# A change to a kernel

A Trainium2 kernel in Tile. Each change is traced through the code before it is run; then its result is given, and at the end why.

## The inputs

From the reference program:

~~~python
D_MODEL = 1024
BATCH = 1
SEQ = 256
DEPTH = 2
N_HEADS_A = 8
HEAD_DIM_A = 64
D_A = N_HEADS_A * HEAD_DIM_A
ATTN_PATTERNS = ((128, 1), (512, 4), (2048, 16))
ATTN_BLOCK = 128
NUM_BUCKETS = 32
MAX_DISTANCE = 2048
N_HEADS_M = 4
HEAD_DIM_M = 128
D_M = N_HEADS_M * HEAD_DIM_M
CONV_K = 4
MLSTM_CHUNK = 128
P_IN = 3 * D_A + 2 * D_M
D_FF = 2816
N_EXPERTS = 8
TOP_K = 2
D_FF_E = 3584
N_DENSE = (DEPTH + 1) // 2
N_MOE = DEPTH // 2
ALPHA = (2.0 * DEPTH) ** 0.25
BETA = (8.0 * DEPTH) ** -0.25
LN_EPS = 1e-5
CONV_CH = D_MODEL // 4
CONV_WIDTH = 31
MOBA_HEADS = 4
MOBA_HEAD_DIM = D_MODEL // 16
MOBA_WIDTH = MOBA_HEADS * MOBA_HEAD_DIM
MOBA_BLOCK = 256
MOBA_TOPK = 3
MOBA_Q_CHUNK = 64
GLA_HEADS = 4
GLA_WIDTH = D_MODEL // 2
GLA_DV = GLA_WIDTH // GLA_HEADS
GLA_DK = GLA_DV // 2
GLA_GATE_RANK = 16
GLA_TAU = 16.0
GLA_CHUNK = 32
MIX_WIDTH = CONV_CH + MOBA_WIDTH + GLA_WIDTH
FFN_CONV_WIDTH = 3
NORM_EPS = 1e-6
NEG_INF = -1e30
COL_A = 2 * CONV_CH
COL_B = 3 * MOBA_WIDTH
def setup_inputs(seed=0):
    out = dict(first_inputs(seed))
    for name, value in second_inputs(seed + 1).items():
        if name != "x":
            out[name + "_2"] = value
    return out
def setup_inputs(seed=0):
    import zlib
    import numpy as np
    out = dict(_drawn_inputs(seed))
    spreads = {}
    factors = {'b_gate': 8.0,
     'conv_b': 2.947,
     'm_norm_g': 6.485,
     'router_b': 7.921,
     'conv_b_2': 2.705,
     'conv_ln_b_2': 6.216,
     'gla_gate_b_2': 2.734,
     'ffn_conv_b_2': 3.057}
    for name, (base, spread) in spreads.items():
        noise = np.random.default_rng([zlib.crc32(name.encode()), seed]).standard_normal(out[name].shape)
        drawn = base * np.exp(spread * noise) if base else spread * noise
        out[name] = __import__('jax').numpy.asarray(drawn.astype(out[name].dtype))
    for name, factor in factors.items():
        out[name] = (out[name] * factor).astype(out[name].dtype)
    return out
~~~

## The kernel

This version passes the check below. Parts that the changes do not touch are left out, as marked.

~~~python
import math
from contextlib import ExitStack
import numpy as np
import concourse.bass as bass
import concourse.tile as tile
from concourse import mybir
F32 = mybir.dt.float32
F32R = mybir.dt.float32r
I32 = mybir.dt.int32
U32 = mybir.dt.uint32
AF = mybir.ActivationFunctionType
OP = mybir.AluOpType
AX = mybir.AxisListType
P = 128
D = 1024
KD = D // P
T = 256
TB = T // P
DEPTH = 2
D_A = 512
H_A, HD_A = 8, 64
H_M, HD_M = 4, 128
N_BUCKETS, MAX_DIST = 32, 2048
PATTERNS = ((128, 1), (512, 4), (2048, 16))
D_FF = 2816
N_E, D_E = 8, 3584
SLOTS = 128
ALPHA = (2.0 * DEPTH) ** 0.25
LN_EPS = 1e-5
NORM_EPS = 1e-6
# ... lines 31 to 37 stand in the diff
        nc = self.nc
        pool = lambda name, **k: ctx.enter_context(tc.tile_pool(name=name, **k))
        self.cp = pool("const", bufs=1)
        self.xp = pool("x", bufs=1)
        self.wp = pool("w", bufs=3)
        self.sp = pool("small", bufs=2)
        self.pm = pool("mm", bufs=4, space=bass.MemoryType.PSUM)
# ... lines 45 to 54 stand in the diff
        nc.vector.memset(self.ones, 1.0)
    def mm(self):
        return self.pm.tile([P, 512], F32, name="mm")
    def tp(self):
        return self.pt.tile([P, 512], F32, name="tp")
    def split(self, hi, lo, src):
        self.nc.scalar.copy(hi, src)
        self.nc.vector.tensor_sub(lo, src, hi.bitcast(F32))
    def weights(self, src, kb, n):
        raw = self.wp.tile([P, WCOLS], F32, name="raw", bufs=4)
        hi = self.wp.tile([P, WCOLS], F32R, name="whi")
        lo = self.wp.tile([P, WCOLS], F32R, name="wlo")
        view = lambda t: t[:, :kb * n].rearrange("p (k n) -> p k n", n=n)
        self.nc.sync.dma_start(view(raw), src.rearrange("(k p) n -> p k n", p=P))
        self.split(hi[:, :kb * n], lo[:, :kb * n], raw[:, :kb * n])
        return view(hi), view(lo)
    def mul3(self, out, lhs, rhs, start, stop):
        mm = self.nc.tensor.matmul
        mm(out, lhs[0], rhs[0], start=start, stop=False)
        mm(out, lhs[0], rhs[1], start=False, stop=False)
        mm(out, lhs[1], rhs[0], start=False, stop=stop)
    def gemm_t(self, w, xT, done, n=256):
        K, N = w.shape
        kb = K // P
        xh, xl = xT
        for c in range(0, N, n):
            wh, wl = self.weights(w[:, c:c + n], kb, n)
            for f in range(0, n // P, 2):
                bank = self.mm().rearrange("p (f t) -> p f t", t=T)
                for j in range(2):
                    s = slice((f + j) * P, (f + j + 1) * P)
                    for k in range(kb):
# ... lines 87 to 109 stand in the diff
        bank = self.tp()
        for j in range(4):
            self.nc.tensor.transpose(bank[:, j * P:(j + 1) * P], src[:, j * P:(j + 1) * P], self.ident)
        v = bank.rearrange("p (j t) -> p j t", t=P)
        t = slice(b * P, (b + 1) * P)
        self.split(xT[0][:, k0:k0 + 4, t], xT[1][:, k0:k0 + 4, t], v)
# ... lines 116 to 120 left out
    def row_bcast(self, pool, name, src, n, tag=None):
        t = pool.tile([P, n], F32, name=name, tag=tag or name)
        self.nc.gpsimd.dma_start(t, bass.AP(tensor=src.tensor, offset=src.offset, ap=[[0, P], [1, n]]))
        return t
    def columns(self, pool, name, rows):
        n = sum(r.shape[0] for r in rows)
        out = pool.tile([P, n], F32, name=name)
        flat = []
        for r in rows:
            flat += [(r, i) for i in range(r.shape[0])]
        for c0 in range(0, n, P):
            part = flat[c0:c0 + P]
            m = len(part)
            raw = self.sp.tile([P, P], F32, name="rows")
            i = 0
            while i < m:
                r, r0 = part[i]
                j = i
                while j < m and part[j][0] is r:
                    j += 1
                self.nc.gpsimd.dma_start(raw[i:j], r[r0:r0 + j - i])
                i = j
            bank = self.tp()
            self.nc.tensor.transpose(bank[:, :m], raw[:m], self.ident[:m, :m])
            self.nc.vector.tensor_copy(out[:, c0:c0 + m], bank[:, :m])
        return out
    def first_xT(self):
        xT = self.new_xT()
        for b in range(TB):
            for k in range(0, KD, 4):
                self.transposed(xT, k, b, self.X[:, b, k * P:(k + 4) * P])
        return xT
    def layer_norm(self, G, B, b, xT=None):
        nc, X = self.nc, self.X
# ... lines 155 to 167 left out
    def rms(self, G, b, out, xT=None):
        nc, X = self.nc, self.X
# ... lines 170 to 173 left out
        for j in range(2):
            s = slice(j * 512, (j + 1) * 512)
            nc.vector.scalar_tensor_tensor(out[:, s], X[:, b, s], rs, G[:, s], op0=OP.mult, op1=OP.mult)
            if xT is not None:
                self.transposed(xT, 4 * j, b, out[:, s])
    def residual(self, ps, b, alpha):
        for j in range(2):
            s = slice(j * 512, (j + 1) * 512)
            if alpha == 1.0:
                self.nc.vector.tensor_add(self.X[:, b, s], self.X[:, b, s], ps[b][j])
# ... lines 184 to 206 stand in the diff
            nc.scalar.copy(self.Tb[:, h:h + 2].rearrange("p h k -> p (h k)"), bank)
    def softmax_head(self, pool, qT, kT, off, blk, bias):
        nc = self.nc
        r = slice(off, off + 64)
# ... lines 211 to 217 stand in the diff
        nc.vector.tensor_reduce(mn[:, 0:1], p[:, 0:128], axis=AX.X, op=OP.min)
        nc.vector.tensor_reduce(mn[:, 1:2], p[:, 128:384], axis=AX.X, op=OP.min)
        return p, mn
# ... lines 221 to 228 stand in the diff
        for j in range(3):
            nc.tensor.transpose(bank[:, j * P:(j + 1) * P], p[:, j * P:(j + 1) * P], self.ident)
        pT = pool.tile([P, 3, P], F32, name="att_pT", bufs=2)
        nc.scalar.copy(pT.rearrange("p j q -> p (j q)"), bank[:, :384])
        return pT
    def dilated(self, pool, qT, kT, v, yT):
        nc = self.nc
        Y = None
        for h in range(H_A):
            blk, off = h // 2, (h % 2) * 64
            p, mn = self.softmax_head(pool, qT, kT, off, blk, self.Tb[:, h])
            den = pool.tile([P, 2], F32, name="att_den", bufs=3)
# ... lines 241 to 243 left out
            nc.vector.tensor_scalar(p[:, 128:384], p[:, 128:384], den[:, 1:2], None, op0=OP.mult)
            pT = self.transpose_p(pool, p)
            if h % 4 == 0:
                Y = self.tp().rearrange("p (b t) -> p b t", t=T)
# ... lines 248 to 250 left out
            nc.tensor.matmul(y[:, 128:256], vh(0), pT[:, 1], start=True, stop=False)
            nc.tensor.matmul(y[:, 128:256], vh(1), pT[:, 2], start=False, stop=True)
# ... lines 253 to 271 stand in the diff
            for j in range(1, 4):
# ... lines 273 to 279 stand in the diff
            dst = vT if s == 2 else qk[:, s]
            for h in range(0, H_M, 2):
                bank = self.tp()
                for j in range(2):
                    src = xm[:, h + j, 3:3 + T] if s == 2 else xc[:, h + j]
                    nc.tensor.matmul(bank[:, j * T:(j + 1) * T], wm[:, s, h + j], src, start=True, stop=True)
                nc.scalar.copy(dst[:, h:h + 2].rearrange("p h t -> p (h t)"), bank)
        v1 = pool.tile([P, TB, H_M, HD_M + 1], F32, name="v1")
        nc.vector.memset(v1[:, :, :, HD_M:], 1.0)
# ... lines 289 to 297 left out
        kt = pool.tile([P, H_M, P], F32, name="kw")
        nc.scalar.copy(kt.rearrange("p h d -> p (h d)"), ktok)
        gp = self.tp()
        for b in range(TB):
            t = slice(b * P, (b + 1) * P)
            for i in range(12):
                src = vT[:, i - 8, t] if i >= 8 else qk[:, i // 4, i % 4, t]
# ... lines 305 to 316 left out
        nc.scalar.activation(er, er, AF.Exp, scale=-1.0)
        nc.scalar.activation(er, er, AF.Ln, bias=1.0)
# ... lines 319 to 327 left out
        nc.scalar.activation(er, er, AF.Exp, scale=-1.0)
# ... lines 329 to 335 left out
        Dx = pool.tile([P, TB, H_M, P], F32, name="t4c")
        for b in range(TB):
            t = slice(b * P, (b + 1) * P)
            bank = self.tp()
            for h in range(H_M):
                o = bank[:, h * P:(h + 1) * P]
                sel = self.sel4[:, h]
# ... lines 343 to 354 left out
        for h in range(0, H_M, 2):
            bank = self.tp()
            for j in range(2):
                nc.tensor.matmul(bank[:, j * 256:j * 256 + HD_M + 1], kt[:, h + j], v1[:, 0, h + j], start=True, stop=True)
            nc.scalar.copy(C[:, h:h + 2], bank.rearrange("p (j e) -> p j e", e=256)[:, :, :HD_M + 1])
        st = pool.tile([P, TB, H_M, P], F32, name="t4a")
        for b in range(TB):
            t = slice(b * P, (b + 1) * P)
            bank = self.tp()
            for h in range(H_M):
# ... lines 365 to 371 stand in the diff
            den = pool.tile([P, H_M], F32, name="m_den", bufs=2)
            mv = pool.tile([P, H_M, 2], F32, name="m_mv", bufs=2)
            for h in range(0, H_M, 2):
                bank = self.tp().rearrange("p (j e) -> p j e", e=256)
                banks.append(bank)
                for j in range(2):
                    o = bank[:, j, :HD_M + 1]
# ... lines 379 to 389 left out
            nc.vector.tensor_mul(var, mv[:, :, 1], den)
            nc.vector.tensor_mul(var, var, den)
            rs = pool.tile([P, H_M], F32, name="m_rs", bufs=2)
            self.rsqrt(rs, var, LN_EPS)
            nc.vector.tensor_mul(rs, rs, den)
            for h in range(H_M):
                nc.vector.tensor_scalar(ym[:, b, h], banks[h // 2][:, h % 2, :HD_M], mv[:, h, 0:1], rs[:, h:h + 1],
                                        op0=OP.subtract, op1=OP.mult)
            y = ym[:, b].rearrange("p h e -> p (h e)")
# ... lines 399 to 441 stand in the diff
                    g = gates[i][:, f:f + 2]
                    nc.vector.tensor_mul(g, g, bank)
                    if i:
                        g0 = gates[0][:, f:f + 2]
                        nc.vector.tensor_add(g0, g0, g)
                        self.split(mT[0][:, f:f + 2], mT[1][:, f:f + 2], g0)
# ... lines 448 to 454 stand in the diff
                self.layer_norm(G, B, b, xT)
        return xT
    def ffn(self, xT):
        nc, a, tc = self.nc, self.a, self.tc
# ... lines 459 to 466 stand in the diff
                self.gemm_t(w13[:, f * P:(f + 2) * P], xT, lambda _, bank: nc.scalar.activation(s, bank, AF.Silu))
                def out(_, bank):
# ... lines 469 to 502 stand in the diff
            nc.vector.max(top, lg)
            ix = pool.tile([P, 8], U32, name="r_ix", bufs=2)
# ... lines 505 to 510 left out
            nc.scalar.activation(e, e, AF.Exp)
# ... lines 512 to 531 left out
        most = pool.tile([1, 8], I32, name="r_most")
# ... lines 533 to 543 left out
        bank = self.tp()
# ... lines 545 to 552 left out
        xg = (pool.tile([P, KD, 2, SLOTS], F32R, name="xgh"), pool.tile([P, KD, 2, SLOTS], F32R, name="xgl"))
# ... lines 554 to 567 left out
    def expert(self, pool, e, pl, plT, xg, gate, hook, alpha):
# ... lines 569 to 576 left out
        hT = []
        def up(c):
            bank = self.mm()
            for k0 in range(0, KD, 4):
                wh, wl = self.weights(w13[k0 * P:(k0 + 4) * P, c:c + 512], 4, 512)
                for k in range(4):
                    kk = k0 + k
# ... lines 584 to 599 left out
        ps = [self.mm(), self.mm()]
        nk = D_E // P
        for k0 in range(0, nk, 2):
            wh, wl = self.weights(w2[k0 * P:(k0 + 2) * P], 2, D)
# ... lines 604 to 609 left out
        for n in range(2):
# ... lines 611 to 614 left out
            nc.scalar.mul(y, ps[n], gs)
            self.split(yh, yl, y)
            for b in range(TB):
                out = self.tp()
                t = slice(b * P, (b + 1) * P)
                nc.tensor.matmul(out, plT[:, j, t], yh, start=True, stop=False)
                nc.tensor.matmul(out, plT[:, j, t], yl, start=False, stop=True)
                if alpha != 1.0:
                    nc.vector.scalar_tensor_tensor(self.X[:, b, s], self.X[:, b, s], alpha, out,
# ... lines 624 to 630 stand in the diff
            state[pair] = pl, plT, self.gather(pool, pl, Xs)
        prepare(0)
        for e in range(N_E):
# ... lines 634 to 649 stand in the diff
                nc.vector.tensor_scalar(rank2, rank, -float(SLOTS), None, op0=OP.add)
# ... lines 651 to 657 stand in the diff
        acc = pool.tile([P, 2, T], F32, name="cf_acc")
        for c in range(2):
            nc.vector.tensor_scalar(acc[:, c], hp[:, c, 0:T], cw(0, c), prm[:, o + c:o + c + 1], op0=OP.mult, op1=OP.add)
# ... lines 661 to 666 stand in the diff
                i = (b * 2 + c) * P
                nc.tensor.transpose(tk[:, i:i + P], acc[:, c, b * P:(b + 1) * P], self.ident)
        xn = pool.tile([P, TB, 2 * P], F32, name="cf_xn")
        for b in range(TB):
            src = tk[:, b * 256:(b + 1) * 256]
            s6 = pool.tile([P, 6], F32, name="cf_s6", bufs=2)
            mv = pool.tile([P, 2], F32, name="cf_mv", bufs=2)
            rs = pool.tile([P, 1], F32, name="cf_rs", bufs=2)
            nc.vector.bn_stats(s6, src)
            nc.vector.bn_aggr(mv, s6)
            self.rsqrt(rs, mv[:, 1:2], LN_EPS)
            nc.vector.tensor_scalar(xn[:, b], src, mv[:, 0:1], rs, op0=OP.subtract, op1=OP.mult)
        bk = self.tp()
        for c in range(2):
# ... lines 681 to 689 stand in the diff
        den = pool.tile([P, 4, TB], F32, name="mb_den")
        O = self.tp().rearrange("p (b h e) -> p b h e", b=TB, h=4)
        for h in range(4):
            p, mn = self.softmax_head(pool, qT, kT, (h % 2) * 64, h // 2, self.causal)
            self.exp_head(p, mn, den[:, h])
# ... lines 695 to 716 left out
        bank = self.tp()
# ... lines 718 to 722 left out
    def gla(self, pool, qk, v, gtok, gw, prm, rg, yT):
        nc = self.nc
        o = 2 * CONV_W
        bank = self.tp()
        for b in range(TB):
            nc.tensor.transpose(bank[:16, b * P:(b + 1) * P], gtok[:, b], self.ident)
        gT = pool.tile([16, T], F32, name="g_gT")
        nc.vector.tensor_copy(gT, bank[:16, :T])
        bank = self.tp()
        for c in range(2):
            nc.tensor.matmul(bank[:, c * T:(c + 1) * T], gw[:, c * P:(c + 1) * P], gT, start=True, stop=True)
        xb = pool.tile([P, 2 * T], F32, name="g_xb")
        for c in range(2):
            nc.scalar.activation(xb[:, c * T:(c + 1) * T], bank[:, c * T:(c + 1) * T], AF.Identity,
# ... lines 737 to 743 stand in the diff
        nc.vector.tensor_tensor_scan(Gc, self.rst32, ax, 0.0, op0=OP.mult, op1=OP.add)
        G3 = Gc.rearrange("p (c i) -> p c i", i=CHUNK)
# ... lines 746 to 748 left out
        nc.scalar.activation(eGf, Gc, AF.Exp, scale=1.0 / 16)
        nc.vector.tensor_sub(ax.rearrange("p (c i) -> p c i", i=CHUNK), G3[:, :, CHUNK - 1:].to_broadcast([P, nch, CHUNK]), G3)
        nc.scalar.activation(Gc, Gc, AF.Exp, scale=-1.0 / 16)
        nc.scalar.activation(ax, ax, AF.Exp, scale=1.0 / 16)
# ... lines 753 to 758 left out
        bank = self.tp()
# ... lines 760 to 768 left out
        for r in range(P // CHUNK):
            rows = slice(r * CHUNK, (r + 1) * CHUNK)
# ... lines 771 to 784 left out
        for hh in range(2):
# ... lines 786 to 809 left out
            for b in range(TB):
                for c in range(2):
                    s = slice((2 * c + hh) * P, (2 * c + hh + 1) * P)
                    i = b * 2 + c
                    nc.vector.scalar_tensor_tensor(yc[:, b, s], O[:, i * P:(i + 1) * P], rs[:, i:i + 1], rg[:, b, s],
                                                   op0=OP.mult, op1=OP.mult)
        for b in range(TB):
# ... lines 817 to 839 stand in the diff
            def conv_in(f, bank):
                if f == 0:
# ... lines 842 to 858 stand in the diff
            ps = self.gemm(w[:, 1792:2304], hT)
# ... lines 860 to 891 stand in the diff
                    c = lambda i: prm[:, i * 44 + f + j:i * 44 + f + j + 1]
                    nc.scalar.activation(y[:, j], bank[:, j], AF.Identity, bias=c(3), scale=c(2))
                    nc.vector.scalar_tensor_tensor(y[:, j, 1:], bank[:, j, :T - 1], c(1), y[:, j, 1:], op0=OP.mult, op1=OP.add)
                    nc.vector.scalar_tensor_tensor(y[:, j, 2:], bank[:, j, :T - 2], c(0), y[:, j, 2:], op0=OP.mult, op1=OP.add)
            for f in range(0, nb, 2):
                s = pool.tile([P, 2, T], F32, name="sil", bufs=2)
                g = pool.tile([P, 2, T], F32, name="gat", bufs=2)
                def up(_, bank):
                    conv(f, bank, s)
                    nc.scalar.activation(s, s, AF.Silu)
                def out(_, bank):
                    conv(nb + f, bank, g)
                    nc.vector.tensor_mul(s, s, g)
# ... lines 905 to 911 stand in the diff
        nc, a = self.nc, self.a
        self.lmask = pool.tile([P, P], F32, name="lmask")
        nc.gpsimd.dma_start(self.lmask, a["c_lmask"])
        self.sel4 = pool.tile([4, 4, P], F32, name="sel4")
        nc.gpsimd.dma_start(self.sel4, a["c_sel4"])
        self.rst128 = pool.tile([4, T], F32, name="rst128")
# ... lines 918 to 925 stand in the diff
        nc.vector.memset(self.rst32, 1.0)
        nc.vector.memset(self.rst32[:, 0:2 * T:CHUNK], 0.0)
        self.gmask = pool.tile([P, 4 * P], U32, name="gmask")
# ... lines 929 to 934 stand in the diff
        self.dram = self.ctx.enter_context(tc.tile_pool(name="dram", bufs=1, space=bass.MemoryType.DRAM))
        def dump():
# ... lines 937 to 970 stand in the diff
            for b in range(TB):
                self.rms(G, b, y[:, b])
                nc.sync.dma_start(o[:, b], y[:, b])
def constants():
    f = np.float32
    ident = np.eye(P, dtype=f)
# ... lines 977 to 986 left out
    hot = np.zeros((N_BUCKETS + 1, 384), f)
    ok = n > 0
    hot[bucket[ok], i[ok]] = 1.0
    hot[N_BUCKETS] = np.where(ok, np.log(np.maximum(n, 1)), -BIG)
# ... lines 991 to 1028 left out
~~~

## The check

Each version is built for the chip and then run in the instruction-level simulator with its race detector on. The run must end, and the outputs must be finite and agree with the reference within bounds. A version can fail by a data race, a semaphore race, a deadlock, NaN or inf, wrong values, a read of memory that it has not written, or a refusal by the build. The simulator fills memory that was never written with NaN and refuses most reads of bytes that still belong to an earlier tile. Tile gives a tile its slot at its first write; tiles of one tag take their slots in the order in which the code first writes them, while other ready work may be reordered; a deadlock over slots is found when the kernel is built.

## Change 1, to the kernel above

~~~diff
--- before.py
+++ after.py
@@ -31,7 +31,7 @@
 CONV_W = 31
 CHUNK = 32
 BIG = 1e30
-WCOLS = 2112
+WCOLS = 2048
 class Net:
     def __init__(self, ctx, tc, a):
         self.tc, self.nc, self.a, self.ctx = tc, tc.nc, a, ctx
@@ -45,10 +45,12 @@
         self.pt = pool("tp", bufs=4, space=bass.MemoryType.PSUM)
         self.X = self.xp.tile([P, TB, D], F32, name="X")
         x = a["x"].rearrange("o (b p) d -> p (o b) d", p=P)
-        for b in range(TB):
-            nc.sync.dma_start(self.X[:, b], x[:, b])
         self.ident = self.cp.tile([P, P], F32, name="ident")
-        nc.sync.dma_start(self.ident, a["c_ident"])
+        nc.gpsimd.dma_start(self.ident, a["c_ident"])
+        for b in range(TB):
+            for j in range(2):
+                s = slice(j * 512, (j + 1) * 512)
+                nc.sync.dma_start(self.X[:, b, s], x[:, b, s])
         self.nhalf = self.cp.tile([P, 8], F32, name="nhalf")
         nc.vector.memset(self.nhalf, -0.5)
         self.ones = self.cp.tile([P, P], F32, name="ones")
@@ -87,23 +89,29 @@
                         self.mul3(bank[:, j], (wh[:, k, s], wl[:, k, s]),
                                   (xh[:, k], xl[:, k]), k == 0, k == kb - 1)
                 done(c // P + f, bank)
-    def gemm(self, w, xT, kb=4, n=512, order=None):
+    def gemm(self, w, xT, kb=4, n=512, order=None, tail=2):
         K, N = w.shape
         xh, xl = xT
         nn = N // n
         ps = [[self.mm()[:, :n] for _ in range(nn)] for _ in range(TB)]
         steps = order or list(range(K // P // kb))
-        for i, k0 in enumerate(steps):
-            wh, wl = self.weights(w[k0 * kb * P:(k0 + 1) * kb * P, :], kb, N)
+        groups = [[i] for i in range(len(steps) - tail)] + [list(range(len(steps) - tail, len(steps)))]
+        for group in groups:
+            ws = [self.weights(w[steps[i] * kb * P:(steps[i] + 1) * kb * P, :], kb, N) for i in group]
             for b in range(TB):
                 t = slice(b * P, (b + 1) * P)
-                for k in range(kb):
-                    kk = k0 * kb + k
-                    for j in range(nn):
-                        s = slice(j * n, (j + 1) * n)
-                        self.mul3(ps[b][j], (xh[:, kk, t], xl[:, kk, t]), (wh[:, k, s], wl[:, k, s]),
-                                  i == 0 and k == 0, i == len(steps) - 1 and k == kb - 1)
+                for i, (wh, wl) in zip(group, ws):
+                    for k in range(kb):
+                        kk = steps[i] * kb + k
+                        for j in range(nn):
+                            s = slice(j * n, (j + 1) * n)
+                            self.mul3(ps[b][j], (xh[:, kk, t], xl[:, kk, t]), (wh[:, k, s], wl[:, k, s]),
+                                      i == 0 and k == 0, i == len(steps) - 1 and k == kb - 1)
         return ps
+    def act(self, *args, **kw):
+        i = self.nc.scalar.activation(*args, **kw)
+        self.last_act = i
+        return i
     def new_xT(self):
         return (self.xp.tile([P, KD, T], F32R, name="xh"), self.xp.tile([P, KD, T], F32R, name="xl"))
     def transposed(self, xT, k0, b, src):
@@ -184,23 +192,26 @@
             else:
                 self.nc.vector.scalar_tensor_tensor(self.X[:, b, s], self.X[:, b, s], alpha, ps[b][j],
                                                     op0=OP.mult, op1=OP.add)
-    def bias_table(self, pool):
+    def bias_rows(self, pool):
         nc, a = self.nc, self.a
         rb = pool.tile([N_BUCKETS + 1, H_A], F32, name="rb")
         nc.vector.memset(rb, 1.0)
         nc.gpsimd.dma_start(rb[:N_BUCKETS], a["rel_bias"])
-        hot = pool.tile([N_BUCKETS + 1, 384], F32, name="hot")
+        hot = pool.tile([N_BUCKETS + 1, 384], F32, name="hot", tag="att_p", bufs=2)
         nc.gpsimd.dma_start(hot, a["c_bucket"])
-        J = pool.tile([P, P], F32, name="J")
+        J = pool.tile([P, P], F32, name="J", tag="att_pT", bufs=2)
         nc.gpsimd.dma_start(J, a["c_flip"])
         bank = self.tp()
         nc.tensor.matmul(bank[:H_A, :384], rb, hot, start=True, stop=True)
-        row = pool.tile([H_A, 384], F32, name="row")
+        row = pool.tile([H_A, 384], F32, name="row", tag="att_p", bufs=2)
         nc.vector.tensor_scalar(row, bank[:H_A, :384], -1.0, None, op0=OP.mult)
         dr = self.dram.tile([H_A, 384], F32, name="rowd")
         nc.gpsimd.dma_start(dr, row)
-        hank = pool.tile([P, H_A, T], F32, name="hank")
+        hank = pool.tile([P, H_A, T], F32, name="hank", tag="gate_a")
         nc.gpsimd.dma_start(hank, bass.AP(tensor=dr.tensor, offset=dr.offset, ap=[[1, P], [384, H_A], [1, T]]))
+        return J, hank
+    def bias_table(self, J, hank):
+        nc = self.nc
         for h in range(0, H_A, 2):
             bank = self.tp()
             nc.tensor.matmul(bank, J, hank[:, h:h + 2].rearrange("p h k -> p (h k)"), start=True, stop=True)
@@ -211,7 +222,7 @@
         S = self.tp()
         nc.tensor.matmul(S[:, 0:128], qT[r, blk, 0:128], kT[r, blk, 0:128], start=True, stop=True)
         nc.tensor.matmul(S[:, 128:384], qT[r, blk, 128:256], kT[r, blk, 0:256], start=True, stop=True)
-        p = pool.tile([P, 384], F32, name="att_p", bufs=3)
+        p = pool.tile([P, 384], F32, name="att_p", bufs=2)
         nc.vector.tensor_add(p[:, 0:128], S[:, 0:128], bias[:, 128:256])
         nc.vector.tensor_add(p[:, 128:384], S[:, 128:384], bias)
         mn = pool.tile([P, 2], F32, name="att_mn", bufs=3)
@@ -221,8 +232,8 @@
     def exp_head(self, p, mn, den):
         nc = self.nc
         nc.scalar.activation(p[:, 0:128], p[:, 0:128], AF.Exp, bias=mn[:, 0:1], scale=-1.0, accum_out=den[:, 0:1])
-        nc.scalar.activation(p[:, 128:384], p[:, 128:384], AF.Exp, bias=mn[:, 1:2], scale=-1.0,
-                             accum_out=den[:, 1:2])
+        self.last_exp = nc.scalar.activation(p[:, 128:384], p[:, 128:384], AF.Exp, bias=mn[:, 1:2], scale=-1.0,
+                                             accum_out=den[:, 1:2])
     def transpose_p(self, pool, p):
         nc = self.nc
         bank = self.tp()
@@ -253,19 +264,12 @@
             if h % 4 == 3:
                 s = slice(blk - 1, blk + 1)
                 self.split(yT[0][:, s], yT[1][:, s], Y)
-    def mlstm(self, pool, l, xm, prm, zg):
-        nc, a = self.nc, self.a
+    def mlstm(self, pool, par, xm, zg):
+        nc = self.nc
         scale = HD_M ** -0.5
+        prm = par["prm"]
         cw = lambda j, h: prm[:, 16 + j * 4 + h:17 + j * 4 + h]
-        wm = pool.tile([P, 3, H_M, P], F32, name="wm")
-        for s in range(2):
-            nc.gpsimd.dma_start(wm[:, s], a["w_qk_m"][l, s].rearrange("h d e -> d h e"))
-        nc.gpsimd.dma_start(wm[:, 2], a["w_v_m"][l].rearrange("h d e -> d h e"))
-        wif = pool.tile([P, 12, 8], F32, name="wif")
-        nc.gpsimd.dma_start(wif, a["w_if"][l].rearrange("(b p) e -> p b e", p=P))
-        bif = pool.tile([P, 8], F32, name="bif")
-        bsrc = a["b_if"][l]
-        nc.gpsimd.dma_start(bif, bass.AP(tensor=bsrc.tensor, offset=bsrc.offset, ap=[[0, P], [1, 8]]))
+        wm, wif, bif = par["wm"], par["wif"], par["bif"]
         xc = pool.tile([P, H_M, T], F32, name="t4a")
         for h in range(H_M):
             nc.vector.tensor_scalar(xc[:, h], xm[:, h, 0:T], cw(0, h), prm[:, 32 + h:33 + h], op0=OP.mult, op1=OP.add)
@@ -273,7 +277,11 @@
                 nc.vector.scalar_tensor_tensor(xc[:, h], xm[:, h, j:j + T], cw(j, h), xc[:, h],
                                                op0=OP.mult, op1=OP.add)
         xcf = xc.rearrange("p h t -> p (h t)")
-        nc.scalar.activation(xcf, xcf, AF.Silu)
+        sg = pool.tile([P, H_M * T], F32, name="sg", tag="t4b")
+        last = self.act(sg, xcf, AF.Sigmoid)
+        nc.vector.tensor_mul(xcf, xcf, sg)
+        with self.tc.issue_after(last.ins):
+            nc.scalar.preload_act_table_set("natural_log_exp_and_others")
         qk = pool.tile([P, 2, H_M, T], F32, name="mqk")
         vT = pool.tile([P, H_M, T], F32, name="vT", tag="t4b")
         for s in range(3):
@@ -365,7 +373,7 @@
                 nc.tensor.matmul(bank[:, h * P:(h + 1) * P], qk[:, 1, h, t], qk[:, 0, h, t], start=True, stop=True)
             nc.vector.scalar_tensor_tensor(st[:, b].rearrange("p h t -> p (h t)"), bank, scale,
                                            Dx[:, b].rearrange("p h t -> p (h t)"), op0=OP.mult, op1=OP.mult)
-        ym = pool.tile([P, TB, H_M, HD_M], F32, name="ym", tag="wm")
+        ym = pool.tile([P, TB, H_M, HD_M], F32, name="ym")
         yT = (pool.tile([P, 4, T], F32R, name="ymh", tag="xm"), pool.tile([P, 4, T], F32R, name="yml", tag="t4b"))
         for b in range(TB):
             banks = []
@@ -399,43 +407,64 @@
             nc.vector.tensor_mul(y, y, zg[:, b])
             self.transposed(yT, 0, b, y)
         return yT
-    def mixer(self, l, xT):
+    def mixer_params(self, l):
+        nc, a, pool = self.nc, self.a, self.b1p
+        rows = lambda t: t.rearrange("(r c) -> r c", c=P)
+        par = {"prm": self.columns(pool, "prm", [rows(a["b_gate"][l]),
+                                                 a["conv_w"][l].rearrange("j (b c) -> (j b) c", c=P),
+                                                 rows(a["conv_b"][l])])}
+        wm = par["wm"] = pool.tile([P, 3, H_M, P], F32, name="wm")
+        for s in range(2):
+            nc.gpsimd.dma_start(wm[:, s], a["w_qk_m"][l, s].rearrange("h d e -> d h e"))
+        nc.gpsimd.dma_start(wm[:, 2], a["w_v_m"][l].rearrange("h d e -> d h e"))
+        wif = par["wif"] = pool.tile([P, 12, 8], F32, name="wif")
+        nc.gpsimd.dma_start(wif, a["w_if"][l].rearrange("(b p) e -> p b e", p=P))
+        par["bif"] = self.row_bcast(pool, "bif", a["b_if"][l], 8)
+        return par
+    def mixer(self, l, xT, par):
         nc, a, tc = self.nc, self.a, self.tc
         w_in = a["w_in"][l]
-        rows = lambda t: t.rearrange("(r c) -> r c", c=P)
+        if par is None:
+            par = self.mixer_params(l)
+        prm = par["prm"]
         with tc.tile_pool(name=f"mix{l}", bufs=1) as pool:
-            prm = self.columns(pool, "prm", [rows(a["b_gate"][l]),
-                                             a["conv_w"][l].rearrange("j (b c) -> (j b) c", c=P),
-                                             rows(a["conv_b"][l])])
+            zg = pool.tile([P, TB, D_A], F32, name="zg")
+            mg = self.row_bcast(pool, "m_g", a["m_norm_g"][l], D_A, tag="t4c")
+            ps = self.gemm(w_in[:, 2048:2560], xT)
+            for b in range(TB):
+                self.act(zg[:, b], ps[b][0], AF.Sigmoid)
+                nc.vector.tensor_mul(zg[:, b], zg[:, b], mg)
             xm = pool.tile([P, H_M, 3 + T], F32, name="xm")
             nc.vector.memset(xm[:, :, 0:3], 0.0)
             self.gemm_t(w_in[:, 1536:2048], xT,
                         lambda f, bank: nc.scalar.copy(xm[:, f:f + 2, 3:3 + T], bank))
+            if l == 0:
+                J, hank = self.bias_rows(pool)
             qT = pool.tile([P, 4, T], F32, name="a_q")
             kT = pool.tile([P, 4, T], F32, name="a_k")
             v = pool.tile([P, TB, D_A], F32, name="a_v")
-            zg = pool.tile([P, TB, D_A], F32, name="zg")
-            mg = self.row_bcast(pool, "m_g", a["m_norm_g"][l], D_A, tag="t4c")
             yaT = (pool.tile([P, 4, T], F32R, name="yah"), pool.tile([P, 4, T], F32R, name="yal"))
-            ps = self.gemm(w_in[:, 2048:2560], xT)
-            for b in range(TB):
-                nc.scalar.activation(zg[:, b], ps[b][0], AF.Sigmoid)
-                nc.vector.tensor_mul(zg[:, b], zg[:, b], mg)
-            ymT = self.mlstm(pool, l, xm, prm, zg)
+            ymT = self.mlstm(pool, par, xm, zg)
             self.gemm_t(w_in[:, 0:512], xT, lambda f, bank: nc.scalar.mul(qT[:, f:f + 2], bank, -(HD_A ** -0.5)))
             self.gemm_t(w_in[:, 512:1024], xT, lambda f, bank: nc.scalar.copy(kT[:, f:f + 2], bank))
             ps = self.gemm(w_in[:, 1024:1536], xT)
             for b in range(TB):
                 nc.scalar.copy(v[:, b], ps[b][0])
+            if l == 0:
+                self.bias_table(J, hank)
             self.dilated(pool, qT, kT, v, yaT)
             gates = (pool.tile([P, 8, T], F32, name="gate_a"), pool.tile([P, 8, T], F32, name="gate_m", tag="mqk"))
             def gate_out(f, bank):
                 for j in range(2):
-                    nc.scalar.activation(gates[f // 8][:, f % 8 + j], bank[:, j], AF.Sigmoid,
+                    nc.scalar.activation(gates[f // 8][:, f % 8 + j], bank[:, j], AF.Identity,
                                          bias=prm[:, f + j:f + j + 1])
             self.gemm_t(a["w_gate"][l], xT, gate_out)
             G = self.row_bcast(pool, "G", a["ln_g"][l, 0], D, tag="a_q")
             B = self.row_bcast(pool, "B", a["ln_b"][l, 0], D, tag="a_k")
+            with tc.issue_after(self.last_exp.ins):
+                for g in gates:
+                    for f in range(0, 8, 4):
+                        nc.scalar.activation(g[:, f:f + 4], g[:, f:f + 4], AF.Sigmoid)
             mT = self.new_xT()
             def branch(i):
                 def out(f, bank):
@@ -448,7 +477,7 @@
                 return out
             self.gemm_t(a["w_br_a"][l], yaT, branch(0), n=512)
             self.gemm_t(a["w_br_m"][l], ymT, branch(1), n=512)
-            ps = self.gemm(a["w_o"][l], mT, kb=2)
+            ps = self.gemm(a["w_o"][l], mT, kb=2, tail=3)
             xT = self.new_xT()
             for b in range(TB):
                 self.residual(ps, b, ALPHA)
@@ -459,8 +488,6 @@
         w13 = a["ffn_w13"][0]
         nb = D_FF // P
         with tc.tile_pool(name="ffn", bufs=1) as pool:
-            G = self.row_bcast(pool, "G", a["ln_g"][0, 1], D)
-            B = self.row_bcast(pool, "B", a["ln_b"][0, 1], D)
             hT = (pool.tile([P, nb, T], F32R, name="hh"), pool.tile([P, nb, T], F32R, name="hl"))
             for f in range(0, nb, 2):
                 s = pool.tile([P, 2, T], F32, name="sil", bufs=2)
@@ -469,34 +496,43 @@
                     nc.vector.tensor_mul(s, s, bank)
                     self.split(hT[0][:, f:f + 2], hT[1][:, f:f + 2], s)
                 self.gemm_t(w13[:, D_FF + f * P:D_FF + (f + 2) * P], xT, out)
-            ps = self.gemm(a["ffn_w2"][0], hT, kb=2)
+            G = self.row_bcast(pool, "G", a["ln_g"][0, 1], D)
+            B = self.row_bcast(pool, "B", a["ln_b"][0, 1], D)
+            ps = self.gemm(a["ffn_w2"][0], hT, kb=2, tail=3)
             xT = self.new_xT()
             for b in range(TB):
                 self.residual(ps, b, ALPHA)
                 self.layer_norm(G, B, b, xT)
         return xT
+    def router_params(self):
+        nc, a = self.nc, self.a
+        self.rw = self.cp.tile([P, KD, N_E], F32, name="rw8")
+        nc.gpsimd.dma_start(self.rw, a["router_w"][0].rearrange("(k p) e -> p k e", p=P))
+        self.rb8 = self.row_bcast(self.cp, "rb8", a["router_b"][0], N_E)
+        self.strict = self.cp.tile([P, P], F32, name="strict")
+        nc.gpsimd.dma_start(self.strict, a["c_strict"])
+        self.iota = self.cp.tile([P, SLOTS], F32, name="iota")
+        nc.gpsimd.dma_start(self.iota, a["c_iota"])
     def router(self, pool, xT):
-        nc, a = self.nc, self.a
-        raw = pool.tile([P, KD, N_E], F32, name="rw")
-        nc.gpsimd.dma_start(raw, a["router_w"][0].rearrange("(k p) e -> p k e", p=P))
-        rwh = pool.tile([P, KD, N_E], F32R, name="rwh")
-        rwl = pool.tile([P, KD, N_E], F32R, name="rwl")
-        self.split(rwh, rwl, raw)
-        rb = pool.tile([P, N_E], F32, name="rb8")
-        src = a["router_b"][0]
-        nc.gpsimd.dma_start(rb, bass.AP(tensor=src.tensor, offset=src.offset, ap=[[0, P], [1, N_E]]))
-        strict = pool.tile([P, P], F32, name="strict")
-        nc.gpsimd.dma_start(strict, a["c_strict"])
-        iota = pool.tile([P, SLOTS], F32, name="iota")
-        nc.gpsimd.dma_start(iota, a["c_iota"])
+        nc = self.nc
+        raw = pool.tile([P, KD, P], F32, name="rw", tag="xgl")
+        nc.vector.memset(raw, 0.0)
+        nc.vector.tensor_copy(raw[:, :, :N_E], self.rw)
+        rw2 = pool.tile([P, 2, KD, P], F32R, name="rw2", tag="xgh")
+        self.split(rw2[:, 0], rw2[:, 1], raw)
+        rb, strict, iota = self.rb8, self.strict, self.iota
+        lT = self.tp()
+        for k in range(KD):
+            self.mul3(lT[:, :T], (rw2[:, 0, k], rw2[:, 1, k]), (xT[0][:, k], xT[1][:, k]), k == 0, k == KD - 1)
+        lTs = pool.tile([N_E, T], F32, name="r_lT")
+        nc.vector.tensor_copy(lTs, lT[:N_E, :T])
         gate = pool.tile([P, TB, N_E], F32, name="r_gate")
         sel = pool.tile([P, TB, N_E], F32, name="r_sel")
         rank = pool.tile([P, TB, N_E], F32, name="r_rank")
         for b in range(TB):
             t = slice(b * P, (b + 1) * P)
             lp = self.tp()
-            for k in range(KD):
-                self.mul3(lp[:, :N_E], (xT[0][:, k, t], xT[1][:, k, t]), (rwh[:, k], rwl[:, k]), k == 0, k == KD - 1)
+            nc.tensor.transpose(lp[:, :N_E], lTs[:, t], self.ident[:N_E, :N_E])
             lg = pool.tile([P, N_E], F32, name="r_lg", bufs=2)
             nc.vector.tensor_add(lg, lp[:, :N_E], rb)
             top = pool.tile([P, 8], F32, name="r_top", bufs=2)
@@ -624,7 +660,7 @@
                                                    op0=OP.mult, op1=OP.add)
                 else:
                     nc.vector.tensor_add(self.X[:, b, s], self.X[:, b, s], out)
-    def experts(self, pool, Xs, gate, sel, rank, iota, alpha):
+    def experts(self, pool, Xs, gate, sel, rank, iota, alpha, later=None):
         state = {}
         def prepare(pair):
             pl, plT = self.place(pool, pair, sel, rank, iota)
@@ -634,16 +670,20 @@
             pl, plT, xg = state[e // 2]
             nxt = (lambda: prepare(e // 2 + 1)) if e % 2 and e + 1 < N_E else None
             self.expert(pool, e, pl, plT, xg, gate, nxt, alpha if e == 0 else 1.0)
+            if e == 1 and later:
+                later()
     def moe(self, xT):
         nc, a, tc = self.nc, self.a, self.tc
         with tc.tile_pool(name="moe", bufs=1) as pool:
-            G = self.row_bcast(pool, "G", a["ln_g"][1, 1], D)
-            B = self.row_bcast(pool, "B", a["ln_b"][1, 1], D)
             gate, sel, rank, iota, most = self.router(pool, xT)
             Xs = [t.rearrange("p k t -> p (k t)").rearrange("p (b d) -> p b d", d=D) for t in self.new_xT()]
             for b in range(TB):
                 self.split(Xs[0][:, b], Xs[1][:, b], self.X[:, b])
-            self.experts(pool, Xs, gate, sel, rank, iota, ALPHA)
+            def later():
+                self.block2_consts()
+            self.experts(pool, Xs, gate, sel, rank, iota, ALPHA, later)
+            G = self.row_bcast(pool, "G", a["ln_g"][1, 1], D, tag="xgh")
+            B = self.row_bcast(pool, "B", a["ln_b"][1, 1], D, tag="xgl")
             n = nc.values_load(most[0:1, 0:1], min_val=0, max_val=T)
             with tc.If(n > SLOTS):
                 rank2 = pool.tile([P, TB, N_E], F32, name="r_rank2")
@@ -651,7 +691,7 @@
                 self.experts(pool, Xs, gate, sel, rank2, iota, 1.0)
             for b in range(TB):
                 self.layer_norm(G, B, b)
-    def conformer(self, pool, l, hp, prm, yT):
+    def conformer_conv(self, pool, hp, prm):
         nc = self.nc
         cw = lambda j, c: prm[:, 2 * j + c:2 * j + c + 1]
         o = 2 * CONV_W
@@ -661,6 +701,10 @@
         for j in range(1, CONV_W):
             for c in range(2):
                 nc.vector.scalar_tensor_tensor(acc[:, c], hp[:, c, j:j + T], cw(j, c), acc[:, c], op0=OP.mult, op1=OP.add)
+        return acc
+    def conformer_norm(self, pool, acc, prm, yT):
+        nc = self.nc
+        o = 2 * CONV_W
         tk = self.tp()
         for b in range(TB):
             for c in range(2):
@@ -681,9 +725,10 @@
             for b in range(TB):
                 i = (c * TB + b) * P
                 nc.tensor.transpose(bk[:, i:i + P], xn[:, b, c * P:(c + 1) * P], self.ident)
-        for c in range(2):
-            nc.scalar.activation(acc[:, c], bk[:, c * T:(c + 1) * T], AF.Silu, bias=prm[:, o + 6 + c:o + 7 + c],
-                                 scale=prm[:, o + 4 + c:o + 5 + c])
+        with self.tc.issue_after(self.last_exp.ins):
+            for c in range(2):
+                nc.scalar.activation(acc[:, c], bk[:, c * T:(c + 1) * T], AF.Silu, bias=prm[:, o + 6 + c:o + 7 + c],
+                                     scale=prm[:, o + 4 + c:o + 5 + c])
         self.split(yT[0][:, 0:2], yT[1][:, 0:2], acc)
     def moba(self, pool, qT, kT, v, g, yT):
         nc = self.nc
@@ -737,7 +782,9 @@
                                  bias=prm[:, o + 2 + c:o + 3 + c])
         ax = pool.tile([P, 2 * T], F32, name="g_ax")
         nc.vector.scalar_tensor_tensor(ax, xb, -1.0, xb, op0=OP.mult, op1=OP.max)
-        nc.scalar.activation(ax, ax, AF.Exp, scale=-1.0)
+        with self.tc.issue_after(self.last_act.ins):
+            nc.scalar.preload_act_table_set("natural_log_exp_and_others")
+            nc.scalar.activation(ax, ax, AF.Exp, scale=-1.0)
         nc.scalar.activation(ax, ax, AF.Ln, bias=1.0)
         nc.vector.scalar_tensor_tensor(ax, xb, 0.0, ax, op0=OP.min, op1=OP.subtract)
         Gc = xb
@@ -817,23 +864,25 @@
             self.transposed(yT, 4, b, yc[:, b])
     def mixer2(self, l):
         nc, a, tc = self.nc, self.a, self.tc
-        rows = lambda t: t.rearrange("(r c) -> r c", c=P)
+        prm = self.par2[l][0]
+        G, mg, gg, gw = self.gains
         w = a["w_in_2"][l]
         with tc.tile_pool(name=f"mix2{l}", bufs=1) as pool:
-            prm = self.columns(pool, "prm", [a["conv_w_2"][l].rearrange("j (b c) -> (j b) c", c=P),
-                                             rows(a["conv_b_2"][l]), rows(a["gla_gate_b_2"][l]),
-                                             rows(a["conv_ln_g_2"][l]), rows(a["conv_ln_b_2"][l])])
-            bc = lambda name, src, n: self.row_bcast(pool, name, src, n)
-            G = bc("G", a["norm_mix_g_2"][l], D)
-            mg = bc("mb_g", a["moba_out_g_2"][l], 256)
-            gg = bc("gl_g", a["gla_out_g_2"][l], 512)
-            gw = pool.tile([16, 256], F32, name="gl_gw")
-            nc.gpsimd.dma_start(gw, a["gla_gate_w_2"][l])
             hT = self.new_xT()
             hn = pool.tile([P, TB, D], F32, name="hn", tag="g_S")
             for b in range(TB):
                 self.rms(G, b, hn[:, b], hT)
             yT = (pool.tile([P, KD, T], F32R, name="yh"), pool.tile([P, KD, T], F32R, name="yl"))
+            gtok = pool.tile([P, TB, 16], F32, name="gtok")
+            rg = pool.tile([P, TB, 512], F32, name="rg")
+            ps = self.gemm(w[:, 2304:2832], hT, kb=2, n=264, tail=3)
+            for b in range(TB):
+                nc.scalar.copy(gtok[:, b], ps[b][0][:, 0:16])
+                self.act(rg[:, b, 0:248], ps[b][0][:, 16:264], AF.Sigmoid)
+                self.act(rg[:, b, 248:512], ps[b][1], AF.Sigmoid)
+                nc.vector.tensor_mul(rg[:, b, 0:248], rg[:, b, 0:248], ps[b][0][:, 16:264])
+                nc.vector.tensor_mul(rg[:, b, 248:512], rg[:, b, 248:512], ps[b][1])
+                nc.vector.tensor_mul(rg[:, b], rg[:, b], gg)
             hp = pool.tile([P, 2, CONV_W - 1 + T], F32, name="hp")
             nc.vector.memset(hp[:, :, 0:CONV_W - 1], 0.0)
             hv = hp[:, :, CONV_W - 1:]
@@ -842,17 +891,9 @@
                     nc.scalar.copy(hv, bank)
                 else:
                     sg = pool.tile([P, 2, T], F32, name="sg")
-                    nc.scalar.activation(sg, bank, AF.Sigmoid)
+                    self.act(sg, bank, AF.Sigmoid)
                     nc.vector.tensor_mul(hv, hv, sg)
-            gtok = pool.tile([P, TB, 16], F32, name="gtok")
-            rg = pool.tile([P, TB, 512], F32, name="rg")
-            ps = self.gemm(w[:, 2304:2832], hT, n=264)
-            for b in range(TB):
-                nc.scalar.copy(gtok[:, b], ps[b][0][:, 0:16])
-            for b in range(TB):
-                nc.scalar.activation(rg[:, b, 0:248], ps[b][0][:, 16:264], AF.Silu)
-                nc.scalar.activation(rg[:, b, 248:512], ps[b][1], AF.Silu)
-                nc.vector.tensor_mul(rg[:, b], rg[:, b], gg)
+            self.gemm_t(w[:, 0:512], hT, conv_in)
             qk = pool.tile([P, 2, 2, T], F32, name="g_qk")
             self.gemm_t(w[:, 1280:1792], hT, lambda f, bank: nc.scalar.copy(qk[:, f // 2], bank))
             vg = pool.tile([P, TB, 512], F32, name="g_v")
@@ -860,32 +901,36 @@
             for b in range(TB):
                 nc.scalar.copy(vg[:, b], ps[b][0])
             self.gla(pool, qk, vg, gtok, gw, prm, rg, yT)
-            self.gemm_t(w[:, 0:512], hT, conv_in)
-            self.conformer(pool, l, hp, prm, yT)
+            cy = self.conformer_conv(pool, hp, prm)
             qT = pool.tile([P, 2, T], F32, name="b_q")
             kT = pool.tile([P, 2, T], F32, name="b_k")
             self.gemm_t(w[:, 512:768], hT, lambda f, bank: nc.scalar.mul(qT, bank, -0.125))
             self.gemm_t(w[:, 768:1024], hT, lambda f, bank: nc.scalar.copy(kT, bank))
             vb = pool.tile([P, TB, 256], F32, name="b_v")
-            ps = self.gemm(w[:, 1024:1280], hT, kb=8, n=256)
+            ps = self.gemm(w[:, 1024:1280], hT, kb=8, n=256, tail=1)
             for b in range(TB):
                 nc.scalar.copy(vb[:, b], ps[b][0])
             self.moba(pool, qT, kT, vb, mg, yT)
-            ps = self.gemm(a["w_out_2"][l], yT, kb=2, order=[1, 0, 2, 3])
+            self.conformer_norm(pool, cy, prm, yT)
+            self.gains = None
+            G = self.row_bcast(self.b2p, "G", a["norm_ffn_g_2"][l], D)
+            ps = self.gemm(a["w_out_2"][l], yT, kb=2, order=[1, 2, 3, 0], tail=3)
             for b in range(TB):
                 self.residual(ps, b, 1.0)
+        self.gain = G
     def ffn2(self, l):
         nc, a, tc = self.nc, self.a, self.tc
+        G = self.gain
         nb = D_FF // P
+        prm = self.par2[l][1]
         w = a["ffn_w_up_2"][l]
         with tc.tile_pool(name=f"ffn2{l}", bufs=1) as pool:
-            prm = self.columns(pool, "prm", [a["ffn_conv_w_2"][l].rearrange("j (b c) -> (j b) c", c=P),
-                                             a["ffn_conv_b_2"][l].rearrange("(r c) -> r c", c=P)])
-            G = self.row_bcast(pool, "G", a["norm_ffn_g_2"][l], D)
             hT = self.new_xT()
             hn = pool.tile([P, TB, D], F32, name="hn")
             for b in range(TB):
                 self.rms(G, b, hn[:, b], hT)
+            if l + 1 < DEPTH:
+                self.next_gains(l + 1)
             uT = (pool.tile([P, nb, T], F32R, name="hh"), pool.tile([P, nb, T], F32R, name="hl"))
             def conv(f, bank, y):
                 for j in range(2):
@@ -905,7 +950,7 @@
                     self.split(uT[0][:, f:f + 2], uT[1][:, f:f + 2], s)
                 self.gemm_t(w[:, f * P:(f + 2) * P], hT, up)
                 self.gemm_t(w[:, D_FF + f * P:D_FF + (f + 2) * P], hT, out)
-            ps = self.gemm(a["ffn_w_down_2"][l], uT, kb=2)
+            ps = self.gemm(a["ffn_w_down_2"][l], uT, kb=2, tail=3)
             for b in range(TB):
                 self.residual(ps, b, 1.0)
     def block1_consts(self, pool):
@@ -918,8 +963,8 @@
         nc.vector.memset(self.rst128, 1.0)
         nc.vector.memset(self.rst128[:, 0:T:P], 0.0)
         self.Tb = pool.tile([P, H_A, T], F32, name="Tb")
-    def block2_consts(self, pool):
-        nc, a = self.nc, self.a
+    def block2_consts(self):
+        nc, a, pool = self.nc, self.a, self.b2p
         self.causal = pool.tile([P, T], F32, name="causal")
         nc.gpsimd.dma_start(self.causal, a["c_causal"])
         self.rst32 = pool.tile([P, 2 * T], F32, name="rst32")
@@ -929,6 +974,23 @@
         nc.gpsimd.dma_start(self.gmask, a["c_gmask"])
         self.attn = pool.tile([P, TB, 4 * P], F32, name="attn")
         nc.vector.memset(self.attn, 0.0)
+        rows = lambda t: t.rearrange("(r c) -> r c", c=P)
+        taps = lambda t: t.rearrange("j (b c) -> (j b) c", c=P)
+        self.par2 = []
+        for l in range(DEPTH):
+            self.par2.append((
+                self.columns(pool, f"pm{l}", [taps(a["conv_w_2"][l]), rows(a["conv_b_2"][l]),
+                                              rows(a["gla_gate_b_2"][l]), rows(a["conv_ln_g_2"][l]),
+                                              rows(a["conv_ln_b_2"][l])]),
+                self.columns(pool, f"pf{l}", [taps(a["ffn_conv_w_2"][l]), rows(a["ffn_conv_b_2"][l])])))
+        self.next_gains(0)
+    def next_gains(self, l):
+        a, pool = self.a, self.b2p
+        bc = lambda name, src, n: self.row_bcast(pool, name, src, n)
+        gw = pool.tile([16, 256], F32, name="gl_gw")
+        self.nc.gpsimd.dma_start(gw, a["gla_gate_w_2"][l])
+        self.gains = (bc("G", a["norm_mix_g_2"][l], D), bc("mb_g", a["moba_out_g_2"][l], 256),
+                      bc("gl_g", a["gla_out_g_2"][l], 512), gw)
     def run(self, out, stop=None, start=0):
         nc, tc = self.nc, self.tc
         o = out.rearrange("o (b p) d -> p (o b) d", p=P)
@@ -937,34 +999,28 @@
             for b in range(TB):
                 nc.sync.dma_start(o[:, b], self.X[:, b])
         with tc.tile_pool(name="b1", bufs=1) as pool:
+            self.b1p = pool
+            xT = self.first_xT()
+            par = self.mixer_params(0)
             self.block1_consts(pool)
-            with tc.tile_pool(name="tb", bufs=1) as tmp:
-                self.bias_table(tmp)
-            xT = self.first_xT()
-            xT = self.mixer(0, xT)
+            xT = self.mixer(0, xT, par)
             if stop == 1:
                 return dump()
+            par = self.mixer_params(1)
+            self.router_params()
             xT = self.ffn(xT)
             if stop == 2:
                 return dump()
-            xT = self.mixer(1, xT)
+            xT = self.mixer(1, xT, par)
             if stop == 3:
                 return dump()
-        self.moe(xT)
-        if stop == 4:
-            return dump()
-        self.block2(dump, o, stop)
-    def block2(self, dump, o, stop):
-        nc, tc = self.nc, self.tc
-        with tc.tile_pool(name="b2", bufs=1) as pool:
-            self.block2_consts(pool)
+        with tc.tile_pool(name="b2", bufs=1) as self.b2p:
+            self.moe(xT)
+            if stop == 4:
+                return dump()
             for l in range(DEPTH):
                 self.mixer2(l)
-                if stop == 5 + 2 * l:
-                    return dump()
                 self.ffn2(l)
-                if stop == 6 + 2 * l:
-                    return dump()
         with tc.tile_pool(name="fin", bufs=1) as pool:
             G = self.row_bcast(pool, "G", self.a["final_g_2"], D)
             y = pool.tile([P, TB, D], F32, name="y_out")
~~~

### Trace

1. The hunks in order.
- WCOLS goes from 2112 to 2048: width of raw (4 slots), whi and wlo (3 each).
- ident moves to the gpsimd queue; X loads in halves.
- gemm gets `tail`: the last steps load their weights together, then loop b.
- bias_table splits; hot and row take tag att_p, J att_pT, hank gate_a; att_p has 2 bufs.
- mlstm: parameters come from b1, Silu becomes Sigmoid times x through sg (tag t4b), a table preload is added, ym gets its own tag.
- mixer: mixer_params, reordered projections, gates as Identity then Sigmoid after last_exp.
- ffn: G and B later. router: constants in cp, logits transposed, rw on xgl, rw2 on xgh.
- moe: `later` builds block-2 constants; G and B take tags xgh and xgl.
- conformer split; gla preload; mixer2 and ffn2 take parameters from b2p; run reordered.

2. Do all weight loads fit 2048 columns? gemm at kb=4, N=512 gives 2048. gemm_t at 8 blocks by 256 gives 2048, and at 4 by 512 gives 2048. kb=2, N=1024 gives 2048, and kb=8, N=256 gives 2048. The 528-wide call now has kb=2, giving 1056. The expert loads shown, (4, 512) and (2, D), give 2048. All fit.

3. Can the tail group starve whi/wlo? For ffn_w2, K=2816 and kb=2 make 11 steps: groups [0]..[7], then [8,9,10]. The last group writes three whi and three wlo before its matmuls, and there are exactly three slots, freed by the earlier groups' matmuls. For w_o, four steps give [0] and [1,2,3]. For K=1024, kb=4, the list of singles is empty and the group is [0,1]. For kb=8, tail=1 gives [0]. Start is set at i==0, k==0 and stop at the last i and last k, for each b's own bank. PSUM holds 2 by 2 banks of the four mm slots. Order [1,2,3,0] uses `steps[i]` for both the rows and kk, so operands match.

4. bias_rows in layer 0: hot takes att_p slot 0, row slot 1, and hot's only read is the matmul before row is written. J sits in one att_pT slot until bias_table, which is written before dilated's first p. hank uses the gate_a slot, 8·256 floats as gate_a has; its readers are in bias_table, ahead of gate_out's first write. The hank read reaches index 127+255=382 of 384. Tb is created in block1_consts, which run calls before mixer. This closes.

5. mlstm: sg (4 KiB, tag t4b) is last read by `nc.vector.tensor_mul(xcf, xcf, sg)`, before vT's first write on that tag. The product x·sigmoid(x) is Silu. In mixer the gate Sigmoid follows last_exp, which dilated, called earlier, sets; branch then reads g after it. gla's last_act is conv_in's Sigmoid, since `self.gemm_t(w[:, 0:512], hT, conv_in)` now precedes gla. conformer_norm follows moba, which calls exp_head, so each named edge points backwards in the code.

6. Layer-1 parameters: mixer_params(1) rewrites prm, wm, wif and bif in b1 with one slot each. Layer 0's last readers (gate_out for prm) come earlier in the code than that call, so the slots can be released. Likewise `G` in b2p: mixer2's rms reads precede the norm_ffn row_bcast, and ffn2's rms reads precede `self.next_gains(l + 1)`.

7. Space in mix: w falls 10·256 B = 2560, ym adds 4096 because wm no longer lends its slot, att_p falls 1536, and cp gains 256+32+512+512 = 1312. Net growth is about 1.3 KiB. Hidden tiles keep the whole sum from being formed, so no refusal can be claimed.

8. Router: raw is memset, then `[:, :, :N_E]` is filled; rw2 is split from it; lT gets 128 rows of which 8 are real, and `lTs` holds those. The transpose uses ident[:8,:8]. The rw and rw2 readers end before gather's first xgh and xgl writes, all in code order. The tags are sound at this place.

9. moe, the other users of xgh and xgl. The writers in code order, in pool "moe" with bufs=1, are:
- rw2 and raw (router).
- gather, through `prepare`, for pairs 0, 1, 2, 3: `xg = (pool.tile([P, KD, 2, SLOTS], F32R, name="xgh"), ... name="xgl"))`, with no bufs argument, hence one slot each.
- `G = self.row_bcast(pool, "G", a["ln_g"][1, 1], D, tag="xgh")` and B on xgl.
- inside `with tc.If(n > SLOTS):` the call `self.experts(pool, Xs, gate, sel, rank2, iota, 1.0)`, which runs `prepare(0)` and so gather again: new xgh and xgl tiles.
- after the If: `self.layer_norm(G, B, b)`, the readers of G and B.

10. Does G release before gather inside the If wants the slot? G gets the sole xgh slot at its DMA write, ahead of the If. Its release depends on all accessors, the last being layer_norm. layer_norm stands after the If and works on X, which the overflow experts also update through `self.X[:, b, s]` additions. So gather's xgh waits for G's release, G's release waits for layer_norm, and layer_norm waits for the experts inside the If, which need that xgh.

11. Could something break the ring? Delaying G's write past the If is excluded, since tiles of one tag are first written in code order. Skipping the If at run time does not help: its body is still scheduled, as a discrete unit, and slots are allocated when the kernel is built. A second slot does not exist. Before the change G and B had their own tags, so the If's gather met only gather's finished tiles. xgl with B forms the same ring.

12. Remaining places: `later` at e==1 runs columns and memsets into b2p, which run opens before moe. par2 and gains are set there, before mixer2 reads them. In ffn2, `self.gain` is set at the end of mixer2. No other fault shows.

13. Weighing: the slot cycle of step 10 is present on every schedule and is met when the kernel is built, before any instruction is simulated. The step 7 space total stays open but gives no evidence of a refusal. The forecast is a deadlock over the xgh/xgl slots.

Verdict before the run: it deadlocks (chance of passing: 4 in 100).

### Result

The version deadlocked.

~~~text
DeadlockException: Deadlock detected!
Tile G_21543 (needed by I-21544, InstDMACopy from kernel.py::131) is waiting for a slot of tag 'G' (without tag= or offset=, a tile's tag is its name) of pool 'b2' (bufs=1); all of that tag's slots are held by G_7634.
Tile gl_gw_21724 (needed by I-21725, InstDMACopy from kernel.py::991) is waiting for a slot of tag 'gl_gw' (without tag= or offset=, a tile's tag is its name) of pool 'b2' (bufs=1); all of that tag's slots are held by gl_gw_7632.
Tile mb_g_21728 (needed by I-21729, InstDMACopy from kernel.py::131) is waiting for a slot of tag 'mb_g' (without tag= or offset=, a tile's tag is its name) of pool 'b2' (bufs=1); all of that tag's slots are held by mb_g_7636.
Tile gl_g_21730 (needed by I-21731, InstDMACopy from kernel.py::131) is waiting for a slot of tag 'gl_g' (without tag= or offset=, a tile's tag is its name) of pool 'b2' (bufs=1); all of that tag's slots are held by gl_g_7638.
Tile xgh_13131 (needed by I-13116, BassTileConditionalBlock from kernel.py::688) is waiting for a slot of tag 'xgh' (without tag= or offset=, a tile's tag is its name) of pool 'moe' (bufs=1); all of that tag's slots are held by G_13098.
If the tiles on a line above must be live at the same time, raise bufs= for their tag or give some of them another tag.
  line 1081, in kernel: with tile.TileContext(nc) as tc:
~~~

## Trying a fix

Step 10 found it: `G_13098` holds moe's only `xgh` slot, `xgh_13131` belongs to conditional block I-13116, and `layer_norm` follows that block. The four `b2` lines are later writes queued behind it. G and B must be first written after the If.

~~~diff
--- before.py
+++ after.py
@@ -683,6 +683,4 @@
                 self.block2_consts()
             self.experts(pool, Xs, gate, sel, rank, iota, ALPHA, later)
-            G = self.row_bcast(pool, "G", a["ln_g"][1, 1], D, tag="xgh")
-            B = self.row_bcast(pool, "B", a["ln_b"][1, 1], D, tag="xgl")
             n = nc.values_load(most[0:1, 0:1], min_val=0, max_val=T)
             with tc.If(n > SLOTS):
@@ -690,4 +688,6 @@
                 nc.vector.tensor_scalar(rank2, rank, -float(SLOTS), None, op0=OP.add)
                 self.experts(pool, Xs, gate, sel, rank2, iota, 1.0)
+            G = self.row_bcast(pool, "G", a["ln_g"][1, 1], D, tag="xgh")
+            B = self.row_bcast(pool, "B", a["ln_b"][1, 1], D, tag="xgl")
             for b in range(TB):
                 self.layer_norm(G, B, b)
~~~

The overflow gather now follows only finished gather tiles on `xgh` and `xgl`. G and B take those slots after the block, and `layer_norm` then frees them. Each needs 1024 floats where the tag holds 2048, so no space is added. The `b2` slots have all their readers ahead of the next write. The open risk is a space total or a value fault that the deadlock hid; neither shows in the printed lines. Chance of passing: 85 in 100.

The patched version passed the check.

The run confirms that the slot cycle is gone and that no fault behind it fails the check; the patched version was not run on a chip. The patch cures the fault and keeps the shared tags. The move past the If is needed only because these one-slot tags are kept; tags of their own, as before the change, would also take G and B out of the cycle, at the price of their space. It gives up one overlap: the loads of G and B can no longer run ahead of the conditional block. The forecast's 1024 against 2048 floats is right. No other printed place shows the same slip.

## Why change 1 failed

The deciding rule is Tile's slot rule: a slot passes to the tag's next tile only after all accessors of its holder, and slots are assigned while the kernel is built, so the conditional block counts whether or not its branch would be taken. Before the change G and B had tags of their own, which kept them out of the way of every `gather`.

On a chip. The build stops while the instructions are being ordered, so no program exists and nothing reaches a chip.

The trace in hindsight. Steps 9 and 10 decided it: the list of every xgh writer, set beside the place of G's readers, gives the cycle. The counts in step 3 hold: four w_o steps as [0] and [1,2,3], and eleven ffn_w2 steps ending in [8,9,10]. So does index 382 in step 4. Step 7 leaves out rb, which bias_rows now makes in the mix pool of layer 0; with its 32 bytes the growth there is 1344 bytes instead of 1312, still about 1.3 KiB.

Step 11's remark on xgl with B fits the code, though the message does not list xgl. The space total that step 7 left open is settled by the patched version, which leaves the mix pool as it was and was built. Step 12 did not mention the waits in pool 'b2'. They are consequences: they went away with a patch that touches none of those tiles.

To carry over. When a tile is moved onto a shared one-slot tag, list every first write of that tag in code order, including those in a helper called again inside a conditional block, and check that the tile's last reader precedes the next such write.
